# A change to a kernel

A Trainium2 kernel in Tile. Each change is traced through the code before it is run; then its result is given, and at the end why.

## The inputs

From the reference program:

~~~python
D_MODEL = 1024
BATCH = 1
SEQ = 1024
DEPTH = 2
N_META = 16
D_RNN = D_MODEL
LRU_HEADS = 16
LRU_HEAD_DIM = D_RNN // LRU_HEADS
CONV_A = 4
LRU_C = 8.0
D_CONV = D_MODEL
CONV_B = 3
N_GROUPS = 4
EXPERTS_PER_GROUP = 8
N_EXPERTS = N_GROUPS * EXPERTS_PER_GROUP
TOP_K = 2
D_EXPERT = D_MODEL // 2
BLK = 128
N_MIXERS = 2
N_A_LAYERS = (DEPTH + 1) // 2
N_B_LAYERS = DEPTH // 2
ALPHA = (2.0 * DEPTH) ** 0.25
BETA = (8.0 * DEPTH) ** -0.25
LN_EPS = 1e-5
kernel_name = "hybrid_rglru_shortconv_hmoe_deepnorm"
_drawn_inputs = setup_inputs
def setup_inputs(seed: int = 0) -> dict:
    key = jax.random.key(seed)
    ks = jax.random.split(key, 24)
    def nrm(k, shape, scale):
        return jax.random.normal(k, shape, jnp.float32) * scale
    u = jax.random.uniform(ks[10], (N_A_LAYERS, D_RNN), jnp.float32, 0.9, 0.999)
    a0 = u ** (1.0 / LRU_C)
    lru_lambda = jnp.log(a0) - jnp.log1p(-a0)
    return {
        "x": nrm(ks[0], (BATCH, SEQ, D_MODEL), 1.0),
        "meta_tokens": nrm(ks[1], (N_META, D_MODEL), 1.0),
        "lru_w_in": nrm(ks[2], (N_A_LAYERS, D_MODEL, 2 * D_RNN), D_MODEL ** -0.5),
        "lru_conv_w": nrm(ks[3], (N_A_LAYERS, CONV_A, D_RNN), CONV_A ** -0.5),
        "lru_conv_b": nrm(ks[4], (N_A_LAYERS, D_RNN), 0.01),
        "lru_w_a": nrm(ks[5], (N_A_LAYERS, LRU_HEADS, LRU_HEAD_DIM, LRU_HEAD_DIM), LRU_HEAD_DIM ** -0.5),
        "lru_b_a": nrm(ks[6], (N_A_LAYERS, D_RNN), 0.01),
        "lru_w_i": nrm(ks[7], (N_A_LAYERS, LRU_HEADS, LRU_HEAD_DIM, LRU_HEAD_DIM), LRU_HEAD_DIM ** -0.5),
        "lru_b_i": nrm(ks[8], (N_A_LAYERS, D_RNN), 0.01),
        "lru_lambda": lru_lambda,
        "lru_w_out": nrm(ks[9], (N_A_LAYERS, D_RNN, D_MODEL), BETA * D_RNN ** -0.5),
        "sc_w_in": nrm(ks[11], (N_B_LAYERS, D_MODEL, 3 * D_CONV), D_MODEL ** -0.5),
        "sc_conv_w": nrm(ks[12], (N_B_LAYERS, CONV_B, D_CONV), CONV_B ** -0.5),
        "sc_w_out": nrm(ks[13], (N_B_LAYERS, D_CONV, D_MODEL), BETA * D_CONV ** -0.5),
        "moe_w_group": nrm(ks[14], (DEPTH, D_MODEL, N_GROUPS), D_MODEL ** -0.5),
        "moe_b_group": nrm(ks[15], (DEPTH, N_GROUPS), 0.01),
        "moe_w_expert": nrm(ks[16], (DEPTH, D_MODEL, N_EXPERTS), D_MODEL ** -0.5),
        "moe_b_expert": nrm(ks[17], (DEPTH, N_GROUPS, EXPERTS_PER_GROUP), 0.01),
        "moe_w_gate": nrm(ks[18], (DEPTH, N_EXPERTS, D_MODEL, D_EXPERT), D_MODEL ** -0.5),
        "moe_w_up": nrm(ks[19], (DEPTH, N_EXPERTS, D_MODEL, D_EXPERT), D_MODEL ** -0.5),
        "moe_w_down": nrm(ks[20], (DEPTH, N_EXPERTS, D_EXPERT, D_MODEL), BETA * D_EXPERT ** -0.5),
        "ln_g": 1.0 + nrm(ks[21], (DEPTH, 2, D_MODEL), 0.02),
        "ln_b": nrm(ks[22], (DEPTH, 2, D_MODEL), 0.02),
    }
def setup_inputs(seed=0):
    import zlib
    import numpy as np
    out = dict(_drawn_inputs(seed))
    spreads = {}
    factors = {'meta_tokens': 2.791,
     'lru_conv_b': 3.072,
     'lru_b_a': 49.766,
     'lru_b_i': 52.925,
     'moe_b_group': 29.095,
     'moe_b_expert': 8.0}
    for name, (base, spread) in spreads.items():
        noise = np.random.default_rng([zlib.crc32(name.encode()), seed]).standard_normal(out[name].shape)
        drawn = base * np.exp(spread * noise) if base else spread * noise
        out[name] = __import__('jax').numpy.asarray(drawn.astype(out[name].dtype))
    for name, factor in factors.items():
        out[name] = (out[name] * factor).astype(out[name].dtype)
    return out
~~~

## The kernel

This version passes the check below. Parts that the changes do not touch are left out, as marked.

~~~python
import math
from contextlib import ExitStack
import concourse.bass as bass
import concourse.tile as tile
from concourse import mybir
from concourse.bass import ds
from concourse.masks import make_identity
from concourse._compat import with_exitstack
F32 = mybir.dt.float32
F32R = mybir.dt.float32r
BF = mybir.dt.bfloat16
I32 = mybir.dt.int32
AF = mybir.ActivationFunctionType
OP = mybir.AluOpType
AX = mybir.AxisListType
D = 1024
S = 1024
NM = 16
T = S + NM
KD = D // 128
NG = 4
NE = 32
F = 512
KF = F // 128
SLOT = 128
ALPHA = math.sqrt(2.0)
# ... lines 27 to 44 stand in the diff
@with_exitstack
def hybrid(ctx, tc, x, meta_tokens, lru_w_in, lru_conv_w, lru_conv_b, lru_w_a, lru_b_a, lru_w_i, lru_b_i,
           lru_lambda, lru_w_out, sc_w_in, sc_conv_w, sc_w_out, moe_w_group, moe_b_group, moe_w_expert,
           moe_b_expert, moe_w_gate, moe_w_up, moe_w_down, ln_g, ln_b, out, dbg=None, cap=SLOT, stop=None):
    nc = tc.nc
    dbg = dbg or {}
    NLV = -(-(S + 2) // SLOT) if cap == SLOT else -(-(S + 2 - cap) // SLOT) + 1
    NCOL = NLV * NE
    NOV = (2 * (S + 2)) // SLOT if cap == SLOT else 64
    cst = ctx.enter_context(tc.tile_pool(name="cst", bufs=1))
    pgs = ctx.enter_context(tc.tile_pool(name="pgs", bufs=1))
    sml = ctx.enter_context(tc.tile_pool(name="sml", bufs=2))
    psp = ctx.enter_context(tc.tile_pool(name="psp", bufs=1, space=bass.MemoryType.PSUM))
    drm = ctx.enter_context(tc.tile_pool(name="drm", bufs=1, space=bass.MemoryType.DRAM))
    ctx.enter_context(tc.manual_schedule())
    V, A, P, PE, SP = nc.vector, nc.scalar, nc.gpsimd, nc.tensor, nc.sync
    A_LIVE, B_LIVE, OUT_LIVE = NPAGES - 15, NPAGES - 9, NPAGES - 10
    live = [0]
    spacer = cst.tile([1, 1], F32, name="spacer")
    def page(dt=F32, name="pg"):
        live[0] += 1
        assert live[0] <= NPAGES, f"{live[0]} pages at {name}"
        return pgs.tile([128, PAGE], dt, name=name, tag="pg", bufs=NPAGES)
    def free(*ts):
        live[0] -= len(ts)
    def bank(name="bk"):
        return psp.tile([128, 512], F32, name=name, tag="bk", bufs=8)
    def f(ap):
        return ap.bitcast(F32)
    def split(src, hi, lo, eng=V):
        A.activation(hi, src, AF.Copy)
        eng.tensor_tensor(lo, src, f(hi), op=OP.subtract)
# ... lines 77 to 81 left out
        items.append(dict(src=src, shape=shape))
# ... lines 83 to 87 left out
    u2_it, u1_it, sc_it = {}, {}, {}
# ... lines 89 to 103 left out
        sc_it[c] = [item(wcol(sc_w_in[0], q * D + 128 * c, 128), (KD, 128)) for q in (2, 1, 0)]
    so_it = [item(wrow(sc_w_out[0], 128 * c, 1), (1, D)) for c in range(KD)]
# ... lines 106 to 108 left out
    def load_next():
        it = items[n_loaded[0]]
        k, n = it["shape"]
        it["raw"] = page(name="wraw")
        it["v"] = lambda t: t[:, :k * n].rearrange("p (k n) -> p k n", k=k)
        SP.dma_start(it["v"](it["raw"]), it["src"])
        n_loaded[0] += 1
    def split_next(eng):
# ... lines 117 to 127 stand in the diff
        while live[0] < maxlive and n_loaded[0] < limit[0]:
            load_next()
    def need(i, ahead=1, eng=V):
        while n_split[0] <= min(i + ahead, limit[0] - 1):
            split_next(eng)
        return items[i]
    def drop(i):
# ... lines 135 to 142 stand in the diff
        if j == 8:
            SP.dma_start(xt[j][:NM, :D], meta_tokens)
        else:
            SP.dma_start(xt[j][:, :D], x[0, 128 * j:128 * j + 128, :])
    for j in (8, 0, 1):
        load_x(j)
    load_next()
# ... lines 150 to 158 stand in the diff
                    (48, lru_b_i[0].rearrange("(c p) -> c p", p=128)),
                    (56, lru_lambda[0].rearrange("(c p) -> c p", p=128)),
                    (64, sc_conv_w[0].rearrange("t (c p) -> (t c) p", p=128)),
                    (88, ln_g[0, 1].rearrange("(c p) -> c p", p=128)),
                    (96, ln_b[0, 1].rearrange("(c p) -> c p", p=128))):
        P.dma_start(par_r[r0:r0 + src.shape[0]], src)
    for w, src in enumerate((ln_g, ln_b)):
        for l in range(2):
            r0 = 16 * w + 8 * l
            P.dma_start(par_r2[r0:r0 + 8], src[l, 0].rearrange("(c p) -> c p", p=128))
    par = cst.tile([128, 136], F32, name="par")
    hb2 = cst.tile([128, 2, KD], F32, name="hb2")
    ecst = cst.tile([128, KD], F32, name="ecst")
# ... lines 172 to 202 stand in the diff
            r = cst.tile([128, 9, 2, 4], F32, name=f"rec{l}")
            V.memset(r, 0.0)
            ri = r.bitcast(I32)
            for w, st in ((0, 0), (1, rows)):
                if l == 0:
                    P.iota(ri[:, 0:1, :, w], pattern=[[0, 1], [st, 2]], base=S, channel_multiplier=1)
# ... lines 209 to 218 stand in the diff
            P.dma_start(b[:, NG:], bass.AP(tensor=be.tensor, offset=be.offset, ap=[[0, 128], [1, NE]]))
            rbias.append(b)
            tabs.append(drm.tile([SLOT * NCOL, 4], F32, name=f"tab{l}"))
            hdr.append(drm.tile([rows, D], F32, name=f"hd{l}"))
            ysd.append(drm.tile([2 * rows, D], F32, name=f"ys{l}"))
        dumm = page(name="dumm")
        P.memset(dumm[:, :512].bitcast(I32), BIG)
        P.memset(dumm[:, :512].rearrange("p (a w) -> p a w", w=4)[:, :, 2:4], 0.0)
        for l in range(2):
            for c0 in range(0, 4 * NCOL, 512):
                n = min(512, 4 * NCOL - c0)
                P.dma_start(tabs[l].rearrange("(s c) w -> s (c w)", s=SLOT)[:, c0:c0 + n], dumm[:, :n])
        free(dumm)
# ... lines 232 to 251 stand in the diff
        for i in range(2):
            V.bn_stats(st[:n, i], s[i][:n] if isinstance(s, list) else s[:n, 512 * i:512 * i + 512])
        mv = sml.tile([128, 2], F32, name="bnmv", bufs=4)
        V.bn_aggr(mv[:n], st[:n])
        ve = sml.tile([128, 1], F32, name="ve", bufs=4)
        V.tensor_scalar(ve[:n], mv[:n, 1:2], EPS, None, op0=OP.add)
        rs = sml.tile([128, 1], F32, name="rs", bufs=6)
        P.tensor_tensor(rs[:n], ve[:n], mhalf[:n], op=OP.pow)
        dst["mv"], dst["rs"] = mv, rs
    def ln_shift(d, n=128):
        nb = sml.tile([128, 1], F32, name="nb", bufs=6)
# ... lines 263 to 267 left out
    def ln_affine(s, h, e0, e1):
        e0.tensor_tensor(s[:, :D], s[:, :D], lnp["g"][:, :D], op=OP.mult)
        e1.tensor_tensor(h[:, :D], s[:, :D], lnp["b"][:, :D], op=OP.add)
# ... lines 271 to 274 left out
    def transposes(src):
        bks = []
        for a in range(2):
# ... lines 278 to 281 left out
            bks.append(bk)
        return bks
    def sm(shape, name, dt=F32, bufs=1):
        return sml.tile([128] + shape, dt, name=name, bufs=bufs)
    def route_logits(l, m, i, hT, st):
        if i == 0:
            st["lg"] = bank("lg")
# ... lines 289 to 302 stand in the diff
            return ap[:, :, None].to_broadcast([128, m, w])
        def row(ap, w):
            return ap[:, None, :w].to_broadcast([128, m, w])
        gm, gi, sg = sm([m], "gm"), sm([m], "gi"), sm([m], "sg")
        tg, c4, rg = sm([m, NG], "tg"), sm([m, NG], "c4"), sm([m, NG], "rg")
        em, tmp = sm([m, NE], "em"), sm([m, NE], "tmp")
        e4 = [128, m, NG, NE // NG]
        vals, dv = sm([2, m], "vals"), sm([2, m], "dv")
        oh, ix = sm([2, m, NE], "oh", bufs=2), sm([2, m], "ix", bufs=2)
# ... lines 312 to 323 left out
        V.tensor_reduce(gm, g4, axis=AX.X, op=OP.max)
        V.tensor_tensor(tg, g4, bc(gm, NG), op=OP.subtract)
        A.activation(tg, tg, AF.Tanh, scale=0.5)
        V.tensor_tensor(c4, g4, bc(gm, NG), op=OP.is_equal)
        V.scalar_tensor_tensor(c4, c4, -64.0, row(iota32b, NG), op0=OP.mult, op1=OP.add)
        V.tensor_reduce(gi, c4, axis=AX.X, op=OP.min)
        V.tensor_tensor(c4, row(iota32, NG), bc(gi, NG), op=OP.not_equal)
        V.scalar_tensor_tensor(em.rearrange("p m (g e) -> p m g e", g=NG), c4[:, :, :, None].to_broadcast(e4), -1e30,
                               L[:, :, NG:].rearrange("p m (g e) -> p m g e", g=NG), op0=OP.mult, op1=OP.add)
        for i in range(2):
# ... lines 334 to 344 left out
            V.tensor_reduce(ix[:, i], tmp, axis=AX.X, op=OP.min)
            next(gates, None)
            V.tensor_tensor(oh[:, i], row(iota32, NE), bc(ix[:, i], NE), op=OP.is_equal)
            if i == 0:
                V.scalar_tensor_tensor(em, oh[:, 0], -3e30, em, op0=OP.mult, op1=OP.add)
        M = sm([m, NE], "M", BF, bufs=2)
        V.tensor_tensor(M, oh[:, 0], oh[:, 1], op=OP.add)
# ... lines 352 to 364 stand in the diff
        for i in range(m):
            o = rk[:, NE * i:NE * i + NE]
            PE.matmul(o, tri, M[:, i], start=True, stop=prev is None and i == 0)
            for q in range(i):
# ... lines 369 to 374 stand in the diff
        for p in parts[2:]:
            V.tensor_tensor(acc, acc, p, op=OP.add)
        macc[l] = acc
        V.tensor_tensor(oh, oh, rk[:, None, :m * NE].rearrange("p i (m e) -> p i m e", m=m)
# ... lines 379 to 385 stand in the diff
        V.tensor_reduce(lv, lq, axis=AX.X, op=OP.add)
        if cap != SLOT:
            ge = sm([2, m], "gec")
            V.tensor_scalar(ge, lv, 1.0, float(SLOT - cap), op0=OP.is_ge, op1=OP.mult)
            V.tensor_tensor(r2, r2, ge, op=OP.add)
        V.scalar_tensor_tensor(r2, r2, float(NCOL), ix, op0=OP.mult, op1=OP.add)
        di = sm([2, m], "di", I32, bufs=2)
        V.scalar_tensor_tensor(di, lv, float(NE - SLOT * NCOL), r2, op0=OP.mult, op1=OP.add)
        for t, j in enumerate(tiles):
            n = 2 if j == META else 128
            for i in range(2):
                P.memset(spacer, 0.0)
                dm = P.indirect_dma_start(out=tabs[l], out_offset=bass.IndirectOffsetOnAxis(ap=di[:n, i, t:t + 1], axis=0),
                                          in_=recs[l][:n, pos + t, i, :], in_offset=None)
# ... lines 400 to 405 stand in the diff
        PE.matmul(cnt, ones, macc[l], start=True, stop=True)
# ... lines 407 to 413 stand in the diff
        nn = cst.tile([1, 1], I32, name=f"nn{l}")
        V.tensor_copy(nn, cum[0:1, NE - 1:NE])
        V.tensor_tensor(jj, nb, cum, op=OP.subtract)
        V.tensor_scalar(jj, jj, pcol, None, op0=OP.add)
        V.tensor_tensor(m2, jj, nb, op=OP.is_lt)
        V.scalar_tensor_tensor(m1, jj, 0.0, m2, op0=OP.is_ge, op1=OP.mult)
        V.tensor_tensor(m2, m1, iota32, op=OP.mult)
        V.scalar_tensor_tensor(m1, jj, 1.0, m1, op0=OP.add, op1=OP.mult)
        V.tensor_reduce(el[:, 0:1], m2, axis=AX.X, op=OP.add)
        V.tensor_reduce(el[:, 1:2], m1, axis=AX.X, op=OP.add)
        V.scalar_tensor_tensor(el[:, 1:2], el[:, 1:2], float(NE), el[:, 0:1], op0=OP.mult, op1=OP.add)
        for q in range(2):
            PE.matmul(tp[:, q], el[:, q:q + 1], ident[:, :NOV], start=True, stop=True)
        li = cst.tile([1, 2, NOV], I32, name=f"li{l}")
# ... lines 428 to 433 stand in the diff
            e = SP.value_load(li[0:1, 0, ds(i, 1)], min_val=0, max_val=NE - 1)
            col = SP.value_load(li[0:1, 1, ds(i, 1)], min_val=0, max_val=NCOL - 1)
# ... lines 436 to 448 stand in the diff
                nw[0] += 1
                SP.dma_start(wp, src)
                return wp
            xv = xT[:, :D].rearrange("p (k n) -> p k n", k=KD)
            tb2 = transposes(og)
            for a, bk in enumerate(tb2):
# ... lines 455 to 463 left out
            hb, hT = hp[:, :F], hp[:, F:2 * F]
# ... lines 465 to 470 left out
            for q in range(KF):
                wv = wload(moe_w_down[l, ds(e, 1), 128 * q:128 * q + 128, :].rearrange("o p n -> p o n"), 1)
                for a in range(2):
                    PE.matmul(tb2[a], hT[:, 128 * q:128 * q + 128], wv[:, 0, 512 * a:512 * a + 512],
                              start=q == 0, stop=q == KF - 1)
            for a in range(2):
# ... lines 477 to 488 stand in the diff
                                 in_offset=bass.IndirectOffsetOnAxis(ap=tv[:, e, 0:1], axis=0),
                                 bounds_check=rows - 1, oob_is_err=False)
        def xpose(e):
            xh, xl = page(F32R, "xh"), page(F32R, "xl")
            for a, bk in enumerate(transposes(xg[e % 2])):
                split(bk, xh[:, 512 * a:512 * a + 512], xl[:, 512 * a:512 * a + 512])
            X[e] = (xh, xl)
        def proj(e, its, bk, part=range(4)):
            xh, xl = X[e]
            for j in part:
                it = need(its[j], LEAD)
                for k in range(2):
                    kk = 2 * j + k
                    sl = slice(128 * kk, 128 * kk + 128)
                    PE.matmul(bk, xh[:, sl], it["h"][:, k], start=kk == 0, stop=False)
# ... lines 504 to 511 stand in the diff
            A.activation(hb, gb, AF.Silu)
            V.tensor_tensor(hb, hb, ub, op=OP.mult)
            HB[e] = hb
        def hpose(e):
            bk = bank("htr")
            hb = HB.pop(e)
            for q in range(KF):
                PE.transpose(bk[:, 128 * q:128 * q + 128], hb[:, 128 * q:128 * q + 128], ident)
            hp = page(F32R, "hp")
# ... lines 521 to 523 left out
        def down(e):
            hp = HB.pop(e)
            hh, hl = hp[:, :F], hp[:, F:2 * F]
            yb = [bank("yb") for _ in range(2)]
            for q in range(KF):
                it = need(down_it[l, e][q], LEAD)
                sl = slice(128 * q, 128 * q + 128)
                for st, w in ((hh, "h"), (hl, "h"), (hh, "l")):
                    for a in range(2):
# ... lines 533 to 557 stand in the diff
                proj(e, gate_it[l, e], gb, range(3))
            if e > 0:
                hpose(e - 1)
            if e < NE:
# ... lines 562 to 564 left out
            if e < NE:
                if e + 1 < NE:
                    xpose(e + 1)
                    if e + 3 < NE:
                        gather(e + 3)
                ub = bank("ub")
# ... lines 571 to 579 stand in the diff
        for i, c_ in enumerate(cols):
            t = page(name="gb")
            v = t[:, :D].rearrange("p (k n) -> p k n", k=KD)
            V.tensor_copy(v, c_[:, :, None].to_broadcast([128, KD, 128]))
# ... lines 584 to 597 stand in the diff
        UNIT = 0.22
        seq = sum(BLOCKS[l], [])
        todo, clk, cnt = [], [0.0], [0]
        gs, res, nrm, hts, st, ys = {}, {}, {}, {}, {}, {}
        group = {j: r for r in ROUTES[l] for j in r}
        def at(t, fn, *args):
            cnt[0] += 1
            todo.append((t, cnt[0], fn, args))
# ... lines 606 to 619 left out
        def s1(j, halves=range(2)):
            for a in halves:
                sl = slice(512 * a, 512 * a + 512)
                V.scalar_tensor_tensor(res[j][:, sl], res[j][:, sl], ALPHA, ys[j][a], op0=OP.mult, op1=OP.add)
        def s2(j):
            nrm[j] = {}
# ... lines 626 to 637 stand in the diff
                hts[j] = page(name="hTr")
            for a in halves:
                bk = bank("tr")
                for i in range(4):
                    k = 4 * a + i
                    PE.transpose(bk[:, 128 * i:128 * i + 128], res[j][:, 128 * k:128 * k + 128], ident)
                A.activation(hts[j][:, 512 * a:512 * a + 512], bk, AF.Copy)
        def lg(j):
            r = group[j]
            route_logits(l, len(r), r.index(j), hts[j], st.setdefault(r[0], {}))
# ... lines 648 to 655 stand in the diff
            gsplit(*gs[j], gp[j], 0, cuts[0])
        need(its[0], 2, P)
        late = last_chunk()
        have = [0]
        def finish():
            for _ in late[have[0]]:
# ... lines 662 to 668 left out
        for bi, tiles in enumerate(BLOCKS[l]):
            last = bi == nb_ - 1
            for j in tiles:
                ys[j] = [bank("wo") for _ in range(2)]
            for a, k in [(a, k) for a in (("l", 0, 1) if last else ("",)) for k in range(KD)]:
                it = need(its[k], 3, P) if bi == 0 else items[its[k]]
# ... lines 675 to 704 left out
                for _ in range(4):
                    if bi == 0 and have[0] < len(late) and next(late[have[0]], None) is None:
                        finish()
                        break
                if not last and k == (KD - 1 if bi == 0 else 3):
                    for j in BLOCKS[l][bi + 1]:
                        whole(j)
# ... lines 712 to 718 stand in the diff
            for i, j in enumerate(tiles):
                t1 = t0 + 3.0 * i
                half = ([1],) if last else ()
                at(t1, s1, j, *half)
                at(t1 + 0.1, s2, j)
                at(t1 + 2.6, tr, j, *half)
                at(t1 + 4.0, s3, j)
                r = group[j]
# ... lines 727 to 749 stand in the diff
            for q in range(2):
                SP.dma_start(y[j][q][:n, :D], ysd[l][q * rows + 128 * j:q * rows + 128 * j + n, :])
            if j not in order:
                order[j] = load_h(l, j)
        def residual(j):
            n = nrow(j)
# ... lines 756 to 758 left out
        def pair(j):
# ... lines 760 to 772 left out
        def add(j):
            n = nrow(j)
            s = order[j][:n, :D]
            src = [s[:, :512], s[:, 512:]]
            if j in RESIDUALS[l]:
                src = [t[:n] for t in st[j]]
# ... lines 779 to 786 left out
        def norm(j):
            n = nrow(j)
            if j not in RESIDUALS[l]:
                ln_normal(order[j], st[j], n)
                return
            ln_shift(st[j], n)
            for h in range(2):
                A.activation(order[j][:n, 512 * h:512 * h + 512], st[j]["src"][h], AF.Identity, bias=st[j]["nb"][:n],
                             scale=st[j]["rs"][:n])
        def affine(j, dst):
# ... lines 797 to 802 left out
                V.scalar_tensor_tensor(order[j][:, sl], order[j][:, sl], st[j]["rs"], lnp["b"][:, sl],
                                       op0=OP.mult, op1=OP.add)
                SP.dma_start(dst[:, sl], order[j][:, sl])
        return load, pair, add, norm, affine, residual
    GRP = [(0, 272), (272, 656), (656, 1040)]
    xh = [page(F32R, "xTh") for _ in range(KD)]
    xl = [page(F32R, "xTl") for _ in range(KD)]
    def x_group(g, mid=None):
# ... lines 811 to 820 left out
        for j, _, _ in mem:
            free(xt[j])
    def in_proj(it, hh, hl, grps, bks):
        for k in range(KD):
            for st, mv in (("h", hh), ("h", hl), ("l", hh)):
                for g in grps:
                    a, b = GRP[g]
                    PE.matmul(bks[g][:, :b - a], it[st][:, k], mv[k][:, a:b],
                              start=k == 0 and st == "h" and mv is hh, stop=k == KD - 1 and st == "l")
    def params():
        bk = bank("par")
# ... lines 832 to 838 stand in the diff
        w1, w2, w3 = (cst.tile([128, KD], F32, name=f"sp{i}") for i in range(3))
        A.activation(w1, lam, AF.Abs)
        V.tensor_scalar(w1, w1, -1.0, None, op0=OP.mult)
        P.tensor_tensor(w2, ecst, w1, op=OP.pow)
        V.tensor_scalar(w1, w2, 2.0, None, op0=OP.add)
        V.reciprocal(w1, w1)
        V.tensor_tensor(w1, w1, w2, op=OP.mult)
        V.tensor_tensor(w2, w1, w1, op=OP.mult)
# ... lines 847 to 850 left out
        V.tensor_tensor(w3, w3, w1, op=OP.mult)
        V.tensor_scalar(w1, lam, -1.0, 0.0, op0=OP.mult, op1=OP.max)
        V.scalar_tensor_tensor(w3, w3, 2.0, w1, op0=OP.mult, op1=OP.add)
        V.tensor_scalar(w1, w3, 2.0, None, op0=OP.mult)
# ... lines 855 to 885 left out
    def lru_gate(c, b0, ch, cl):
        wh, wl = gw["ai"[b0]]
        sl = slice(128 * c, 128 * c + 128)
        bks = [bank("gt") for _ in GRP]
        for st, mv in ((wh, ch), (wh, cl), (wl, ch)):
# ... lines 891 to 934 left out
    for g in range(3):
# ... lines 936 to 942 left out
        in_proj(w1, xh, xl, [g], bb)
    drop(u2_it[0])
    drop(u1_it[0])
# ... lines 946 to 955 stand in the diff
                pass
    def chain(*gens):
        for g_ in gens:
            yield from g_
# ... lines 960 to 966 stand in the diff
        drop(u2_it[c + 1])
        u2 = lru_evac(c + 1, ba)
        for _ in range(min(c, 2)):
            next(small, None)
# ... lines 971 to 991 left out
    drain(small)
# ... lines 993 to 998 left out
        for nm in "ai":
# ... lines 1000 to 1006 left out
    def resid0(j, r):
# ... lines 1008 to 1010 left out
        else:
            SP.dma_start(r[:, :D], x[0, 128 * j:128 * j + 128, :])
    out_proj(0, gp, wo_it, resid0, [768, 896, D], last_chunk, sc_it[1][0] + 1)
    if "h1" in dbg:
        SP.dma_start(dbg["h1"], hdr[0])
        SP.dma_start(dbg["tab0"], tabs[0])
# ... lines 1017 to 1025 stand in the diff
        return
    GRP = [(0, 258), (258, 642), (642, 1026)]
    MEM = [[META, 0, 1], [2, 3, 4], [5, 6, 7]]
# ... lines 1029 to 1034 stand in the diff
            for it, bk in zip(ws, bks):
                for st, mv in (("h", hh), ("h", hl), ("l", hh)):
                    PE.matmul(bk[:, :hi_ - lo_], it[st][:, k], mv[k][:, lo_:hi_], start=k == 0 and st == "h" and mv is hh,
                              stop=k == KD - 1 and st == "l")
        for k in range(KD):
            bk = bank("htr")
# ... lines 1041 to 1051 left out
        if META in MEM[g]:
# ... lines 1053 to 1062 left out
    stores = list(range(8))
# ... lines 1064 to 1080 left out
    def sc_gate(c, bks):
        zc = zt.pop(c)
        for j in range(8):
            if c == 0:
                gp[j] = page(name="g")
            g = next(i for i, m in enumerate(MEM) if j in m)
            o = 2 + 128 * j - GRP[g][0]
            V.tensor_tensor(gp[j][:, 128 * c:128 * c + 128], zc[:, 128 * j:128 * j + 128], bks[g][:, o:o + 128],
                            op=OP.mult)
# ... lines 1090 to 1101 stand in the diff
        for (c, q), bk in zip(first, bks):
            sc_evac(c, q, g, bk)
            yield True
    parts = []
    def step(n):
        for _ in range(n):
# ... lines 1108 to 1114 stand in the diff
        if i < len(seq):
# ... lines 1116 to 1147 stand in the diff
            for _ in sc_gate(c, b_):
                pass
    def resid1(j, r):
# ... lines 1151 to 1158 stand in the diff
            affine(j, dst)
            free(order[j])
            return
        h = page(name="h")
# ... lines 1163 to 1169 stand in the diff
        if j == 1:
            load_ln(1, 1)
    for j in range(10):
        if j < 8:
            pair(j)
# ... lines 1175 to 1183 left out
def kernel(**inputs):
# ... lines 1185 to 1191 left out
    for name in _INS:
        a = _np.ascontiguousarray(inputs[name])
        arrays[f"in_{name}_dram"] = a
        args.append(nc.dram_tensor(f"in_{name}_dram", a.shape, _mybir.dt.from_np(a.dtype), kind="ExternalInput").ap())
    for i, (shape, dtype) in enumerate(_OUTS):
        dt = _mybir.dt.from_np(_np.dtype(dtype))
        args.append(nc.dram_tensor(f"out_{i}_dram", shape, dt, kind="ExternalOutput").ap())
# ... lines 1199 to 1202 left out
~~~

## The check

Each version is built for the chip and then run in the instruction-level simulator with its race detector on. The run must end, and the outputs must be finite and agree with the reference within bounds. A version can fail by a data race, a semaphore race, a deadlock, NaN or inf, wrong values, a read of memory that it has not written, or a refusal by the build. The simulator fills memory that was never written with NaN and refuses most reads of bytes that still belong to an earlier tile. Tile gives a tile its slot at its first write; tiles of one tag take their slots in the order in which the code first writes them, while other ready work may be reordered; a deadlock over slots is found when the kernel is built. The race detector takes semaphore waits and drains, with what follows from them, as order. Queue order serves between TensorE's matmuls and transposes, except in the row-tile case below; on another engine it does not order a compute instruction's write after an earlier compute instruction's read, whatever the distance. It also counts as data races, when nothing orders them, two engines on one PSUM bank and 32-partition quadrant, reads included; two matmuls from different row tiles of one tiling mode into one bank and quadrant; and two Pool instructions in which different Q7 cores both read or both write the same 16 partitions, the cores being counted from each operand's start partition. A wait on an engine's compute instruction covers its earlier compute instructions. Most reads of SBUF or PSUM bytes last written under another tensor's name are refused, padding included.

## Change 1, to the kernel above

~~~diff
--- before.py
+++ after.py
@@ -27,18 +27,14 @@
 EPS = 1e-5
 PAGE = 1040
 NPAGES = 45
+SPARE = 7
 BIG = 1 << 20
 META = 8
 BLOCKS = [[[META, 0, 1], [2], [3], [4], [5], [6], [7]], [[0, 1, 2], [3], [4], [5], [6], [7]]]
 ROUTES = [[[META, 0, 1], [2, 3], [4, 5], [6, 7]], [[0, 1, 2], [3, 4, 5], [6, 7]]]
-START = 5
-SKEW = 3
-LAG = 3
-STEP = (4, 0)
-AH0 = [[META, 0, 1, 2, 3], [4, 5]]
-AH1 = [range(8), []]
-RESIDUALS = [(META, 0, 1), (0, 1, 2, 3)]
-PAIRS = [(META, 0, 1), range(8)]
+AHEAD_H = [[META, 0, 1, 2, 3], range(8)]
+RESIDUALS = [(0, 1), (0, 1, 2)]
+PAIRS = [(0, 1), range(8)]
 DIRECT = (6, 7)
 G0 = math.sqrt(2.0 / math.pi)
 G1 = G0 * 0.044715
@@ -117,11 +113,11 @@
         if n_loaded[0] == n_split[0]:
             load_next()
         it = items[n_split[0]]
+        w = it["shape"][0] * it["shape"][1]
         it["hi"], it["lo"] = page(F32R, "whi"), page(F32R, "wlo")
-        w = it["shape"][0] * it["shape"][1]
         split(it["raw"][:, :w], it["hi"][:, :w], it["lo"][:, :w], eng)
+        it["h"], it["l"] = it["v"](it["hi"]), it["v"](it["lo"])
         free(it["raw"])
-        it["h"], it["l"] = it["v"](it["hi"]), it["v"](it["lo"])
         n_split[0] += 1
     limit = [wo_it[-1] + 1]
     def pump(maxlive):
@@ -135,8 +131,6 @@
         free(items[i]["hi"], items[i]["lo"])
     ident = cst.tile([128, 128], F32, name="ident")
     make_identity(nc, ident)
-    alpha = cst.tile([128, 128], F32, name="alpha")
-    V.tensor_scalar(alpha, ident, ALPHA, None, op0=OP.mult)
     xt = {}
     def load_x(j):
         xt[j] = page(name="xt")
@@ -150,9 +144,10 @@
     load_next()
     for j in range(2, 8):
         load_x(j)
-    par_pg = page(name="par_r")
-    par_r = par_pg[:104, :128]
-    par_r2 = par_pg[:32, 128:256]
+    yout = cst.tile([128, D], F32, name="yout")
+    xg = [cst.tile([128, D], F32, name=f"xg{i}") for i in range(2)]
+    par_r = yout[:104, :128]
+    par_r2 = yout[:32, 128:256]
     for r0, src in ((0, lru_conv_w[0].rearrange("t (c p) -> (t c) p", p=128)),
                     (32, lru_conv_b[0].rearrange("(c p) -> c p", p=128)),
                     (40, lru_b_a[0].rearrange("(c p) -> c p", p=128)),
@@ -172,31 +167,37 @@
     V.memset(ecst, math.e)
     mhalf = cst.tile([128, 1], F32, name="mhalf")
     V.memset(mhalf, -0.5)
-    gw, gw_raw = {}, []
-    recs, wr, rbias, tabs, hdr, ysd = [], [], [], [], [], []
+    gw = {}
+    recs, rbias, tabs, hdr, ysd = [], [], [], [], []
+    wr = cst.tile([128, KD, NG + NE], F32, name="wr")
+    tab = cst.tile([128, NE, 4], F32, name="tab")
     h2d = drm.tile([S, D], F32, name="h2d")
     iota32, iota32b, onef, vmask, pcol, lcol, thr = (cst.tile([128, n], F32, name=nm) for nm, n in
                                    (("iota32", NE), ("iota32b", NE), ("onef", NE), ("vmask", 1), ("pcol", 1), ("lcol", 1),
                                     ("thr", 16)))
-    tri, ones = (cst.tile([128, 128], BF, name=nm) for nm in ("tri", "ones"))
-    xg = [cst.tile([128, D], F32, name=f"xg{i}") for i in range(2)]
+    tri, ones, rank1 = (cst.tile([128, 128], BF, name=nm) for nm in ("tri", "ones", "rank1"))
+    idcol = cst.tile([128, 11], BF, name="idcol")
     wsum = [cst.tile([128, NG + NE], F32, name=f"ws{l}") for l in range(2)]
-    jpg = []
     def load_gates():
-        for nm, w in (("a", lru_w_a), ("i", lru_w_i)):
-            t = page(name="gwraw")
+        for t, w in zip(xg, (lru_w_a, lru_w_i)):
             P.memset(t[:, :D], 0.0)
             tv = t[:, :D].rearrange("p (c n) -> p c n", c=KD)
             for s in range(2):
                 P.dma_start(tv[64 * s:64 * s + 64, :, 64 * s:64 * s + 64],
                             w[0].rearrange("(c s) d e -> s d c e", s=2)[s])
-            gw_raw.append(t)
+    def load_router(l):
+        P.dma_start(wr[:, :, :NG], moe_w_group[l].rearrange("(k p) n -> p k n", p=128))
+        P.dma_start(wr[:, :, NG:], moe_w_expert[l].rearrange("(k p) n -> p k n", p=128))
     def small_constants():
+        load_router(0)
         P.iota(iota32, pattern=[[1, NE]], base=0, channel_multiplier=0, allow_small_or_imprecise_dtypes=True)
-        jpg.append(page(name="jp"))
-        jp = jpg[0][:, :128]
+        jp = yout[:, :128]
         P.iota(jp, pattern=[[1, 128]], base=0, channel_multiplier=-1, allow_small_or_imprecise_dtypes=True)
         V.memset(ones, 1.0)
+        P.iota(rank1, pattern=[[1, 128]], base=1, channel_multiplier=0, allow_small_or_imprecise_dtypes=True)
+        P.iota(idcol[:, :9], pattern=[[128, 9]], base=0, channel_multiplier=0, allow_small_or_imprecise_dtypes=True)
+        P.iota(idcol[:, 9:10], pattern=[[0, 1]], base=0, channel_multiplier=1, allow_small_or_imprecise_dtypes=True)
+        V.memset(idcol[:, 10:11], -float(BIG))
         P.iota(thr, pattern=[[SLOT, 16]], base=cap, channel_multiplier=0, allow_small_or_imprecise_dtypes=True)
         for l in range(2):
             rows = S + (2 if l == 0 else 0)
@@ -209,10 +210,6 @@
                 o = 1 - l
                 P.iota(ri[:, o:o + 8, :, w], pattern=[[128, 8], [st, 2]], base=0, channel_multiplier=1)
             recs.append(r)
-            w = cst.tile([128, KD, NG + NE], F32, name=f"wr{l}")
-            P.dma_start(w[:, :, :NG], moe_w_group[l].rearrange("(k p) n -> p k n", p=128))
-            P.dma_start(w[:, :, NG:], moe_w_expert[l].rearrange("(k p) n -> p k n", p=128))
-            wr.append(w)
             b = cst.tile([128, NG + NE], F32, name=f"rb{l}")
             bg, be = moe_b_group[l], moe_b_expert[l]
             P.dma_start(b[:, :NG], bass.AP(tensor=bg.tensor, offset=bg.offset, ap=[[0, 128], [1, NG]]))
@@ -232,20 +229,18 @@
         for t in xg:
             P.memset(t, 0.0)
     def late_constants():
-        jp = jpg[0]
+        jp = yout[:, :128]
         V.tensor_scalar(iota32b, iota32, 64.0, None, op0=OP.add)
         V.tensor_scalar(tri, jp[:, :128], 0.0, None, op0=OP.is_gt)
         V.tensor_scalar(vmask, jp[:, 0:1], -2.0, None, op0=OP.is_gt)
         V.tensor_scalar(pcol, jp[:, 0:1], -1.0, None, op0=OP.mult)
         V.tensor_scalar(lcol, jp[:, 0:1], -float(SLOT), float(cap), op0=OP.mult, op1=OP.add)
         V.memset(onef, 1.0)
-        free(jp)
     lnp = {}
     def load_ln(l, n):
-        for key, w in (("g", ln_g), ("b", ln_b)):
-            t = page(name="ln" + key)
+        for t, (key, w) in zip(xg, (("g", ln_g), ("b", ln_b))):
             src = w[l, n]
-            SP.dma_start(t[:, :D], bass.AP(tensor=src.tensor, offset=src.offset, ap=[[0, 128], [1, D]]))
+            SP.dma_start(t, bass.AP(tensor=src.tensor, offset=src.offset, ap=[[0, 128], [1, D]]))
             lnp[key] = t
     def ln_stats(s, dst, n=128):
         st = sml.tile([128, 2, 6], F32, name="bnst", bufs=3)
@@ -289,14 +284,14 @@
         v = hT[:, :D].rearrange("p (k n) -> p k n", k=KD)
         n = NG + NE
         for k in range(KD):
-            PE.matmul(st["lg"][:, n * i:n * i + n], v[:, k], wr[l][:, k, :], start=k == 0, stop=k == KD - 1)
+            PE.matmul(st["lg"][:, n * i:n * i + n], v[:, k], wr[:, k, :], start=k == 0, stop=k == KD - 1)
     def route_pick(l, m, pos, tiles, nrm, st):
         n = NG + NE
-        L, sh = sm([m, n], "L"), sm([m, n], "Lsh")
+        L = sm([m, n], "L")
         for i, j in enumerate(tiles):
-            V.scalar_tensor_tensor(sh[:, i], wsum[l], nrm[j]["nb"], rbias[l], op0=OP.mult, op1=OP.add)
+            V.scalar_tensor_tensor(L[:, i], wsum[l], nrm[j]["nb"], rbias[l], op0=OP.mult, op1=OP.add)
         for i, j in enumerate(tiles):
-            V.scalar_tensor_tensor(L[:, i], st["lg"][:, n * i:n * i + n], nrm[j]["rs"], sh[:, i],
+            V.scalar_tensor_tensor(L[:, i], st["lg"][:, n * i:n * i + n], nrm[j]["rs"], L[:, i],
                                    op0=OP.mult, op1=OP.add)
         g4 = L[:, :, :NG]
         def bc(ap, w):
@@ -352,13 +347,17 @@
         if META in tiles:
             i = tiles.index(META)
             V.tensor_scalar(M[:, i], M[:, i], vmask, None, op0=OP.mult)
-        st["M"] = M
+        m0 = sm([m], "m0", bufs=2)
+        V.tensor_copy(m0, M[:, :, 0])
+        st.update(M=M, m0=m0)
         V.tensor_scalar(dv, dv, 0.5, 0.5, op0=OP.mult, op1=OP.add)
         V.tensor_tensor(recs[l][:, pos:pos + m, :, 2].rearrange("p m i -> p i m"), dv,
                         sg[:, None, :].to_broadcast([128, 2, m]), op=OP.mult)
         st.update(oh=oh, ix=ix)
     scat = []
-    def route_send(l, m, pos, tiles, st):
+    slot0 = [cst.tile([128, 1], F32, name=f"slot0{l}") for l in range(2)]
+    row0 = cst.tile([128, 1], I32, name="row0")
+    def route_send(l, m, pos, tiles, st, early, mid, late):
         oh, ix, M = st["oh"], st["ix"], st["M"]
         rk = bank("rk")
         prev = macc.get(l)
@@ -369,6 +368,10 @@
                 PE.matmul(o, ones, M[:, q], start=False, stop=prev is None and q == i - 1)
             if prev is not None:
                 PE.matmul(o, ones, prev, start=False, stop=True)
+        q0 = sm([m], "q0", bufs=2)
+        V.scalar_tensor_tensor(q0, rk[:, :NE * m].rearrange("p (m e) -> p m e", m=m)[:, :, 0], 1.0, st["m0"],
+                               op0=OP.add, op1=OP.mult)
+        early(q0)
         acc = sm([NE], "macc", BF, bufs=2)
         parts = [M[:, i] for i in range(m)] + ([prev] if prev is not None else [])
         V.tensor_tensor(acc, parts[0], parts[1], op=OP.add)
@@ -379,7 +382,8 @@
                         .to_broadcast([128, 2, m, NE]), op=OP.mult)
         r2 = sm([2, m], "r2")
         V.tensor_reduce(r2, oh, axis=AX.X, op=OP.add)
-        lq = sm([2, m, 16], "lq")
+        mid(q0)
+        lq = sm([m, NE], "tmp").rearrange("p m (i q) -> p i m q", i=2)
         V.tensor_tensor(lq, r2[:, :, :, None].to_broadcast([128, 2, m, 16]),
                         thr[:, None, None, :].to_broadcast([128, 2, m, 16]), op=OP.is_ge)
         lv = sm([2, m], "lv")
@@ -400,6 +404,8 @@
                 for o in scat:
                     tc.declare_no_dep(dm.ins, o.ins, reason="rows of other slots")
                 scat.append(dm)
+            if t == 0:
+                late()
     def overflow_list(l):
         ps = bank("cnt")
         cnt, nbp, tp = ps[:, :NE], ps[:, NE:2 * NE], ps[0:1, 2 * NE:2 * NE + 2 * NOV].rearrange("p (a b) -> p a b", a=2)
@@ -407,7 +413,8 @@
         lev = sm([NE], "olev", BF)
         V.tensor_scalar(lev, cnt, lcol, None, op0=OP.is_gt)
         PE.matmul(nbp, ones, lev, start=True, stop=True)
-        nb, cum, jj, m1, m2 = (sm([NE], f"ov{i}") for i in range(5))
+        ov = sm([5, NE], "oh", bufs=2)
+        nb, cum, jj, m1, m2 = (ov[:, i] for i in range(5))
         el = sm([2], "oel")
         V.tensor_copy(nb, nbp)
         V.tensor_tensor_scan(cum, onef, nb, 0.0, op0=OP.mult, op1=OP.add)
@@ -428,6 +435,11 @@
         V.tensor_copy(li, tp)
         return li, nn
     over = {}
+    def gather0(l):
+        rows = S + (2 if l == 0 else 0)
+        P.indirect_dma_start(out=xg[0], out_offset=None, in_=hdr[l],
+                             in_offset=bass.IndirectOffsetOnAxis(ap=row0, axis=0),
+                             bounds_check=rows - 1, oob_is_err=False)
     def overflow(l, li, nn, rows):
         n = nc.values_load(nn[0:1, 0:1], min_val=0, max_val=NOV)
         with tc.For_i(0, n, 1) as i:
@@ -436,13 +448,13 @@
             tb = sm([4], "tbo")
             SP.dma_start(tb, tabs[l].rearrange("(s c) w -> s c w", s=SLOT)[:, ds(col, 1), :].rearrange("s c w -> s (c w)"))
             tbi = tb.bitcast(I32)
-            og = page(name="oxg")
-            P.memset(og[:, :D], 0.0)
+            og = xg[1]
+            P.memset(og, 0.0)
             P.indirect_dma_start(out=og[:, :D], out_offset=None, in_=hdr[l],
                                  in_offset=bass.IndirectOffsetOnAxis(ap=tbi[:, 0:1], axis=0),
                                  bounds_check=rows - 1, oob_is_err=False)
             xT, hp = page(name="oxT"), page(name="ohp")
-            ow = [page(name="ow") for _ in range(2)]
+            ow = [yout, page(name="ow")]
             nw = [0]
             def wload(src, k):
                 wp = ow[nw[0] % 2][:, :D].rearrange("p (k n) -> p k n", k=k)
@@ -477,12 +489,9 @@
                 V.tensor_scalar(og[:, 512 * a:512 * a + 512], tb2[a], tb[:, 2:3], None, op0=OP.mult)
             P.indirect_dma_start(out=ysd[l], out_offset=bass.IndirectOffsetOnAxis(ap=tbi[:, 1:2], axis=0),
                                  in_=og[:, :D], in_offset=None, bounds_check=2 * rows - 1, oob_is_err=False)
-            free(xT, hp, og, *ow)
-    def moe(l, rows, ahead):
-        tab = cst.tile([128, NE, 4], F32, name=f"tabs{l}")
+            free(xT, hp, ow[1])
+    def moe(l, rows, ahead, before):
         tv = tab.bitcast(I32)
-        SP.dma_start(tab.rearrange("p e w -> p (e w)"),
-                     tabs[l].rearrange("(s c) w -> s (c w)", s=SLOT)[:, :NE * 4])
         X = {}
         def gather(e):
             P.indirect_dma_start(out=xg[e % 2], out_offset=None, in_=hdr[l],
@@ -504,8 +513,9 @@
                     PE.matmul(bk, xl[:, sl], it["h"][:, k], start=False, stop=False)
                     PE.matmul(bk, xh[:, sl], it["l"][:, k], start=False, stop=kk == KD - 1)
                 drop(its[j])
-                pump(MOE_LIVE)
-        LEAD, MOE_LIVE = 3, NPAGES - 7
+                pump(room)
+        LEAD = 2
+        room = NPAGES - 4
         HB = {}
         def act(e, gb, ub):
             hb = sm([F], "hb")
@@ -533,25 +543,24 @@
                         PE.matmul(yb[a], st[:, sl], it[w][:, 0, 512 * a:512 * a + 512],
                                   start=q == 0 and st is hh and w == "h", stop=q == KF - 1 and w == "l")
                 drop(down_it[l, e][q])
-                pump(MOE_LIVE)
+                pump(room)
             free(hp)
-            y = page(name="y")
+            y = yout
             for a in range(2):
                 A.activation(y[:, 512 * a:512 * a + 512], yb[a], AF.Copy, scale=tab[:, e, 2:3])
             P.memset(spacer, 0.0)
             st = P.indirect_dma_start(out=ysd[l], out_offset=bass.IndirectOffsetOnAxis(ap=tv[:, e, 1:2], axis=0),
                                       in_=y[:, :D], in_offset=None, bounds_check=2 * rows - 1, oob_is_err=False)
-            free(y)
             for o in ysc:
                 tc.declare_no_dep(st.ins, o.ins, reason="rows of other slots")
             ysc.append(st)
-        gather(0)
         need(gate_it[l, 0][0], 1)
-        overflow(l, *over[l], rows)
+        SP.dma_start(tab.rearrange("p e w -> p (e w)"),
+                     tabs[l].rearrange("(s c) w -> s (c w)", s=SLOT)[:, :NE * 4])
         gather(1)
         xpose(0)
         gather(2)
-        pump(MOE_LIVE)
+        pump(room)
         for e in range(NE + 1):
             if e < NE:
                 gb = bank("gb")
@@ -571,9 +580,10 @@
                 proj(e, up_it[l, e], ub)
                 free(*X.pop(e))
                 if e == NE - 1:
-                    ahead(SP)
+                    ahead()
                 act(e, gb, ub)
-        ahead(P)
+        before()
+        overflow(l, *over[l], rows)
     def router(l):
         n = NG + NE
         cols = [par[:, c0 + 8 * l:c0 + 8 * l + 8] for c0 in (104, 120)]
@@ -584,14 +594,14 @@
             yield
             bk = bank("rb")[:, :n]
             for k in range(KD):
-                PE.matmul(bk, v[:, k], wr[l][:, k, :], start=k == 0, stop=k == KD - 1)
+                PE.matmul(bk, v[:, k], wr[:, k, :], start=k == 0, stop=k == KD - 1)
             free(t)
             if i == 0:
                 V.tensor_copy(wsum[l], bk)
             else:
                 V.tensor_tensor(rbias[l], rbias[l], bk, op=OP.add)
             yield
-        V.tensor_tensor(wr[l], wr[l], cols[0][:, :, None].to_broadcast([128, KD, n]), op=OP.mult)
+        V.tensor_tensor(wr, wr, cols[0][:, :, None].to_broadcast([128, KD, n]), op=OP.mult)
     def gsplit(hi, lo, src, a, b):
         split(src[:, a:b], hi[:, a:b], lo[:, a:b])
     def out_proj(l, gp, its, resid, cuts, last_chunk, upto):
@@ -626,12 +636,12 @@
             ln_stats(res[j], nrm[j])
         def s3(j):
             ln_normal(res[j], nrm[j])
+            ln_affine(res[j], res[j], P, P)
             if j != seq[-1]:
-                s4(j, P)
-        def s4(j, eng):
-            ln_affine(res[j], res[j], eng, eng)
+                store(j, P)
+        def store(j, eng):
             n = 2 if j == META else 128
-            P.dma_start(hdr[l][128 * j:128 * j + n, :], res[j][:n, :D])
+            eng.dma_start(hdr[l][128 * j:128 * j + n, :], res[j][:n, :D])
             free(res[j])
         def tr(j, halves=range(2)):
             if j not in hts:
@@ -648,8 +658,43 @@
             free(hts[j])
         def pick(r):
             route_pick(l, len(r), seq.index(r[0]), r, nrm, st[r[0]])
+        def slots(q0, i):
+            H = sm([128], "H", BF)
+            V.tensor_scalar(H, rank1, q0[:, i:i + 1], None, op0=OP.is_equal)
+            return H
+        def rows(H, j, ids, beg, end):
+            for q, c_ in enumerate((j, 9, 10)):
+                PE.matmul(ids, H, idcol[:, c_:c_ + 1], start=beg and q == 0, stop=end and q == 2)
         def send(r):
-            route_send(l, len(r), seq.index(r[0]), r, st[r[0]])
+            hs, ids = {}, {}
+            def put(i):
+                hs[i] = slots(q0_[0], i)
+            def take(i):
+                o = bank("ids")[:, :1]
+                rows(hs[i], r[i], o, True, True)
+                V.tensor_tensor(slot0[l], slot0[l], o, op=OP.add)
+            def early(q0):
+                q0_.append(q0)
+                if r[-1] == seq[-1]:
+                    ids[0] = bank("ids")[:, :1]
+                    for i, j in enumerate(r):
+                        rows(slots(q0, i), j, ids[0], i == 0, i == len(r) - 1)
+            def mid(q0):
+                if r[-1] == seq[-1]:
+                    V.tensor_tensor(row0, slot0[l], ids[0], op=OP.add)
+            def late_():
+                if r[-1] == seq[-1]:
+                    gather0(l)
+            q0_ = []
+            if r[-1] == seq[-1]:
+                store(seq[-1], SP)
+                pump(NPAGES - SPARE)
+            route_send(l, len(r), seq.index(r[0]), r, st[r[0]], early, mid, late_)
+            if r[-1] != seq[-1]:
+                for i in range(len(r)):
+                    at(clk[0] + 2 + 2 * i, put, i)
+                    at(clk[0] + 3.5 + 2 * i, take, i)
+        V.memset(slot0[l], float(BIG))
         first = BLOCKS[l][0]
         for j in first:
             gs[j] = (page(F32R, "gh"), page(F32R, "gl"))
@@ -712,7 +757,7 @@
                         fetch(j)
                 run(clk[0])
                 if bi:
-                    pump(OUT_LIVE)
+                    pump(OUT_LIVE + (3 if last else 0))
             for j in tiles:
                 free(*gs[j])
             t0 = clk[0]
@@ -727,23 +772,23 @@
                 at(t1 + 4.5, lg, j)
                 if j == r[-1]:
                     at(t1 + 6.0, pick, r)
-                    at(t1 + 12.0 + len(r), send, r)
-        pump(OUT_LIVE)
+                    at(t1 + 9.0 + len(r), send, r)
+        pump(OUT_LIVE + 3)
         run(1e9)
-        s4(seq[-1], V)
         over[l] = overflow_list(l)
-        free(lnp["g"], lnp["b"])
         scat.clear()
-        pump(NPAGES - 7)
+        pump(NPAGES - SPARE)
     def nrow(j):
         return 2 if j == META else 128
-    def load_h(l, j, eng=SP):
+    def load_h(l, j):
         t = page(name="hres")
-        eng.dma_start(t[:nrow(j), :D], hdr[l][128 * j:128 * j + nrow(j), :])
+        SP.dma_start(t[:nrow(j), :D], hdr[l][128 * j:128 * j + nrow(j), :])
         return t
     def combine(l, order):
         rows = S + (2 if l == 0 else 0)
         y, st = {}, {}
+        alpha = sm([F], "hb")[:, :128]
+        V.tensor_scalar(alpha, ident, ALPHA, None, op0=OP.mult)
         def load(j):
             n = nrow(j)
             y[j] = [page(name="cy") for _ in range(2)]
@@ -832,7 +877,6 @@
         PE.transpose(bk[:, :104], par_r, ident[:104, :104])
         PE.transpose(bk[:, 104:136], par_r2, ident[:32, :32])
         V.tensor_copy(par, bk[:, :136])
-        free(par_pg)
         V.tensor_scalar(hb2, par[:, 40:56].rearrange("p (a c) -> p a c", a=2), 0.5, None, op0=OP.mult)
     def softplus():
         lam = par[:, 56:64]
@@ -946,10 +990,9 @@
     need(u1_it[1], 0)
     u2 = lru_evac(0, ba)
     cv = lru_conv(0, *u2)
-    for nm, t in zip("ai", gw_raw):
+    for nm, t in zip("ai", xg):
         gw[nm] = (page(F32R, "gwh"), page(F32R, "gwl"))
         split(t[:, :D], gw[nm][0][:, :D], gw[nm][1][:, :D])
-        free(t)
     def drain(*gens):
         for g_ in gens:
             for _ in g_:
@@ -960,7 +1003,7 @@
     u1 = lru_gelu_evac(bb)
     drain(lru_gelu(*u1))
     small_constants()
-    small = chain(router(0), router(1))
+    small = router(0)
     for c in range(KD):
         ba = [bank("ip") for _ in GRP]
         in_proj(need(u2_it[c + 1], 2), xh, xl, range(3), ba)
@@ -1017,9 +1060,14 @@
     if stop == "mixA":
         return
     order = {}
-    def ahead(l, tiles, eng):
-        order.update((j, load_h(l, j, eng)) for j in tiles[eng is P])
-    moe(0, S + 2, lambda eng: ahead(0, AH0, eng))
+    def ahead(l):
+        order.update((j, load_h(l, j)) for j in AHEAD_H[l])
+    comb = []
+    def before(l):
+        comb.append(combine(l, order))
+        for j in RESIDUALS[l][:1]:
+            comb[-1][-1](j)
+    moe(0, S + 2, lambda: ahead(0), lambda: before(0))
     if "ys0" in dbg:
         SP.dma_start(dbg["ys0"], ysd[0])
     if stop == "moe0":
@@ -1029,6 +1077,7 @@
     seq = sum(MEM, [])
     hh = [page(F32R, "hTh") for _ in range(KD)]
     hl = [page(F32R, "hTl") for _ in range(KD)]
+    LAG = 5
     def h_group(g, ws, bks):
         lo_, hi_ = GRP[g]
         def products(k):
@@ -1090,12 +1139,11 @@
             if j % 3 == 2:
                 yield True
         free(zc)
-    load, pair, add, norm, _, residual = combine(0, order)
-    for j in RESIDUALS[0]:
+    load, pair, add, norm, _, residual = comb.pop()
+    for j in RESIDUALS[0][1:]:
         residual(j)
     first = [(0, 0), (0, 1), (1, 0)]
     ws = [need(sc_it[c][q], 0) for c, q in first]
-    bks = {}
     def h_part(g):
         bks = [bank("ip") for _ in first]
         yield from h_group(g, ws, bks)
@@ -1108,7 +1156,7 @@
             if parts and next(parts[0], None) is None:
                 parts.pop(0)
     AHEAD = 4
-    for i in range(len(seq) + SKEW):
+    for i in range(len(seq) + 3):
         for q in (range(AHEAD) if i == 0 else [i + AHEAD - 1]):
             if q < len(seq):
                 load(seq[q])
@@ -1116,32 +1164,35 @@
             pair(seq[i])
         if 2 <= i < len(seq) + 2:
             add(seq[i - 2])
-        step(STEP[0])
-        if SKEW <= i < len(seq) + SKEW:
-            norm(seq[i - SKEW])
-        step(STEP[1])
-        if i >= START and (i - START) % 3 == 0 and (i - START) // 3 < 3:
-            parts.append(h_part((i - START) // 3))
+        step(5)
+        if i >= 3:
+            norm(seq[i - 3])
+        if i >= len(seq):
+            limit[0] = so_it[-1] + 1
+            pump(NPAGES - 8)
+        if i >= 5 and i % 3 == 2:
+            parts.append(h_part(i // 3 - 1))
     step(99)
     load_ln(0, 1)
-    limit[0] = so_it[-1] + 1
     for c, q in first:
         drop(sc_it[c][q])
+    load_router(1)
+    small = router(1)
     for c in range(KD):
         for q in range(3):
             if (c, q) not in first:
                 b_ = [bank("ip") for _ in GRP]
-                in_proj(need(sc_it[c][q]), hh, hl, range(3), b_)
+                in_proj(need(sc_it[c][q], 2 if c == 0 else 1), hh, hl, range(3), b_)
                 drop(sc_it[c][q])
                 for g in range(3):
                     sc_evac(c, q, g, b_[g])
             if q == 1:
                 sc_conv(c)
+            if c:
+                next(small, None)
             pump(B_LIVE - (8 if c < 2 else 0))
             if stores:
                 h_store(stores.pop(0))
-                if not stores:
-                    free(lnp["g"], lnp["b"])
         if c == KD - 1:
             free(*hh, *hl)
         else:
@@ -1151,8 +1202,8 @@
         SP.dma_start(r[:, :D], h2d[128 * j:128 * j + 128, :])
     out_proj(1, gp, so_it, resid1, [896, D], lambda: [sc_gate(KD - 1, b_)], len(items))
     order = {}
-    moe(1, S, lambda eng: ahead(1, AH1, eng))
-    load, pair, add, norm, affine, residual = combine(1, order)
+    moe(1, S, lambda: ahead(1), lambda: before(1))
+    load, pair, add, norm, affine, residual = comb.pop()
     def last(j):
         dst = out[0, 128 * j:128 * j + 128, :]
         if j in DIRECT:
@@ -1163,7 +1214,7 @@
         ln_affine(order[j], h, V, P)
         SP.dma_start(dst, h[:, :D])
         free(order[j], h)
-    for j in RESIDUALS[1]:
+    for j in RESIDUALS[1][1:]:
         residual(j)
     for j in range(8):
         load(j)
~~~

### Trace

1. The diff in order.
- Constants: `SPARE = 7`; START, SKEW, LAG and STEP go; RESIDUALS and PAIRS shrink.
- `split_next`: lines reordered.
- `alpha` leaves `cst`; `par_pg` becomes views of the new `yout`.
- One `wr` and one `tab` replace per-layer copies; `rank1`, `idcol`, `slot0`, `row0` are new. Gate weights and LN rows go into `xg`, and `jp` into `yout`.
- `route_pick`: `L` built in place, `m0` added. `route_send`: `q0`, hooks, `lq` under tag `tmp`. `overflow_list`: `ov` under tag `oh`.
- `gather0` replaces `gather(0)`; overflow runs after the experts with `xg[1]` and `yout`; `y` is `yout`; LEAD is 2, `room` 41.
- `out_proj`: `store`, `slots`, `rows`, early/mid/late; larger pumps.
- `combine`: `alpha` under tag `hb`; one residual issued by `before`.
- Stage B: second router load, LAG 5, new loop indices.

2. Is the new row table exact in bf16? `idcol[:, :9]` holds 0, 128 ... 1024, column 9 holds 0..127, column 10 holds -1048576, and `rank1` holds 1..128. All are representable. For a token of expert 0 with rank k, `q0` = (k+1)·1, so `H` has its one at column k. The three products give 128j + p - BIG, and `slot0` starts at BIG, leaving 128j + p. META is j = 8, giving 1024 + p, which matches `base=S`. A token outside expert 0 has `q0` = 0 and matches nothing. Rank 128 or above gives 129 or more and also matches nothing, as level-1 rows should.

3. Does slot k agree with `tab`? The table index is rank·NCOL + column, viewed as `(s c) w`, so level 0 and expert 0 sit at partition = rank. `tri` is strict, so rank counts earlier tokens, and the `prev` matmul adds earlier groups. It agrees.

4. Are all groups in `slot0` before `row0` is formed? Earlier groups queue put at +2+2i and take at +3.5+2i. For layer 0, [4,5] sends at t0(5)+11 and its last take falls near +16.5; [6,7] sends at t0(7)+11. A block is 48 matmuls of about 0.22, so t0(7) is roughly t0(5)+21. For layer 1, three tiles end near +19.5 against +32. The inside of `run` is left out, but these times leave about 12 units. `put(1)` at 4 follows `take(0)` at 3.5, so single-slot `H` never waits on a later matmul. In `early`, `H` is consumed by PE before the next write.

5. PSUM for `ids`: `bank("ids")[:, :1]` takes its own bank. Three matmuls accumulate with start only on the first, and across tiles only for i == 0. The Trainium skill (PSUM) says `first_mm` clears a whole bank over the written quadrants; no other group shares this bank, so none is cleared. `q0` reads PSUM `rk` with SBUF `m0`, one PSUM input, which VectorE allows.

6. `xg[0]` is written by `gather0` while it was `lnp["g"]`. Last affine: `s3` at t1+4. Send comes at t1+9+len, and begins with `store(seq[-1], SP)`. The gather reads `hdr` after that store and writes `xg[0]` after the affine reads; Tile tracks all three. The gather's index `row0` is written in `mid`, before the scatter loop calls `late()`. Unfilled slots keep LN values: finite, weight 0, destination BIG, dropped by `bounds_check`. This closes on the memset of `dumm`.

7. Other `xg` and `yout` lives. Gate raws are split before `small_constants()` zeroes `xg`. `yout` holds `par_r`, then `jp`, then `y`, then an overflow weight. `lru_conv(0, ...)`, which comes before `small_constants()`, uses parameters, so the transposes of `par_r` should precede `jp`; the `params` call is in left-out lines. `late_constants` reads exactly the 128 columns that the iota writes. The hidden first `load_ln` must follow the zeroing; its place cannot be read here.

8. Shared tags. `lq` takes [m,32] under `tmp` and uses (2,16) of it: every element is written before the reduce. `ov` needs 5·32 floats, `oh` up to 192. `alpha` waits for the last `hpose`, already issued; overflow uses `hp[:, :F]`, not tag `hb`, so no cycle appears. The next `act` comes after all `alpha` reads.

9. Pages, limit 45. `pump(room)` stops at 41. With `xpose(e+1)` at e = 0 live is 43; a split peaks at 45, settles at 44, and drop gives 42. The next trips peak at 44, then 43. Gate plus `hp`: 42, peak 44. The assert `<= 45` holds, exactly met. At moe start: 38, splits to 40, X to 42, first proj peak 44. After the last block 38 plus at most two `hTr` gives 40. In stage B `pump(NPAGES - 8)` leaves 37; six come off by drops, then eight `gp` pages come on. The evac pages are hidden, so the peak cannot be formed fully; it looks near but under 45.

10. Bytes per partition. Pages 45·4160 = 187200. Visible `cst`, padded to 32: `yout` and `xg` 12288, `wr` 1152, `tab` 512, others about 4288, in all about 18240. Visible `sml`: about 7200, with `hb` 2048, `oh` 1536, `em` and `tmp` 768. Sum near 212640 against the about 208 KiB usable that the Trainium skill (SBUF) gives. Growth is about 4864 added less 3648 removed, or 1.2 KiB. The margin is at most a few hundred bytes and hidden small tiles could consume it. The visible sum fits.

11. Banks around overflow: `before` holds two residual banks, and the visible overflow code needs two for `tb2` plus gate, up and transpose, around seven of eight. It fits if slots come from the free pool.

12. Combine loop: parts start at i = 5, 8, 11 for g = 0, 1, 2. Norms of META,0,1 end at i = 5; 2,3,4 at 8; 5,6,7 at 11. Each norm precedes its append. `comb.pop()` returns closures over the same `order` dict, and tile 0 is in both AHEAD_H lists.

13. Router 1: `load_router(1)` rewrites `wr` after layer 0's logits. The generator has four yields plus a final multiply; it gets 21 calls for c = 1..7, so it finishes before layer 1's logits. `tab` is reloaded only after layer 0's reads.

14. Weighing: no ordering or value fault was found. The remaining risks are the SBUF margin and the stage B page peak, both build-time. The riskiest new access is the gather into `xg[0]` through `row0`, closed by `store(seq[-1], SP)` ahead of `route_send` and by `V.tensor_tensor(row0, slot0[l], ids[0], op=OP.add)`. A pass is expected.

Verdict before the run: it passes the check (chance of passing: 76 in 100).

### Result

The version passed the check.

## Why change 1 passed

A near version deadlocked:

~~~text
DeadlockException: Deadlock detected!
Tile tr_18617 (needed by I-18578, BassTileLoopBlock from kernel.py::448) is waiting for a slot of tag 'bk' of pool 'psp' (bufs=8); only 4 of that tag's slots are held (by cb_18556, cb_18557, cb_18560, cb_18561), but this control-flow block can't start until as many are free as its body uses.
If the tiles on a line above must be live at the same time, raise bufs= for their tag or give some of them another tag.
  line 1255, in kernel: with _tile.TileContext(nc) as tc:
~~~

From that version to this one (the hunks that bear on the fault; 9 others are left out):

~~~diff
--- before.py
+++ after.py
@@ -34,11 +34,7 @@
 ROUTES = [[[META, 0, 1], [2, 3], [4, 5], [6, 7]], [[0, 1, 2], [3, 4, 5], [6, 7]]]
 AHEAD_H = [[META, 0, 1, 2, 3], range(8)]
-RESIDUALS = [(0, 1), (0, 1, 2, 3)]
+RESIDUALS = [(0, 1), (0, 1, 2)]
 PAIRS = [(0, 1), range(8)]
 DIRECT = (6, 7)
-LASTL, PUMPL = -3, 38
-R0, R1 = 3, 2
-PRE = (1, 2)
-SEND = 9.0
 G0 = math.sqrt(2.0 / math.pi)
 G1 = G0 * 0.044715
@@ -1071,5 +1066,5 @@
     def before(l):
         comb.append(combine(l, order))
-        for j in RESIDUALS[l][:PRE[l]]:
+        for j in RESIDUALS[l][:1]:
             comb[-1][-1](j)
     moe(0, S + 2, lambda: ahead(0), lambda: before(0))
~~~

The tightest place is the overflow loop, which now runs after `before()`. `before()` leaves residual banks of tag `bk` live until the later combine. With `for j in RESIDUALS[l][:1]` one tile is started before the loop.

The near version sliced `[:PRE[l]]` with `PRE = (1, 2)`. Its message lists four held banks, all named `cb`: two per residual tile, so likely layer 1, since `PRE[0]` is 1. Of eight, four were free, and the message says the block "can't start until as many are free as its body uses". The body therefore uses more than four.

The holders' releases come from combine work coded after the loop, so neither side can go first. One residual holds two and leaves six, and the passing run shows that is enough: the body uses five or six. The printed body shows `tb2` (two banks); the lines likely asking for the rest are left out.

On a chip. No chip run of this version is shown, and a pass in the simulator leaves that open.

The trace in hindsight. Step 11 decided it: two residual banks plus about five for the loop, seven of eight. The two runs bound the body at five or six, so its count fits, but the gate, up and transpose banks rested on left-out lines. 

The pass settles the build-time doubts of steps 9 and 10: stage B's page peak stays within 45 and the SBUF total fits. It also settles the hidden place of the first `load_ln` in step 7 and the hidden `run` behind step 4, as far as the simulator checks them. Step 14 named the `row0` gather as the riskiest access, while the near run failed on step 11's banks.

To carry over. When a runtime loop is moved behind code that keeps PSUM tiles live, add those held banks to the banks of the same tag that the loop body first writes itself, for each layer, because Tile can't start the block while too few of that tag's slots are free for its body.
